# A change to a kernel

A Trainium2 kernel in raw Bass. Each change is traced through the code before it is run; then its result is given, and at the end why.

## The inputs

From the reference program:

~~~python
D_MODEL = 1024
BATCH = 1
SEQ = 256
DEPTH = 2
CTX_LEN = 256
GRID_W = 64
N_MOD = 9
D_FF = 2816
NORM_EPS = 1e-6
RWKV_HEAD = 64
D_RWKV = 3 * D_MODEL // 4
RWKV_HEADS = D_RWKV // RWKV_HEAD
DECAY_RANK = 64
ICLR_RANK = 64
GATE_RANK = 128
DECAY_SCALE = 0.606531
GN_EPS = 64e-5
D_FOURIER = D_MODEL // 4
FOURIER_GROUPS = 4
FOURIER_GROUP = D_FOURIER // FOURIER_GROUPS
D_A_IN = 3 * D_RWKV + DECAY_RANK + ICLR_RANK + GATE_RANK
D_EVEN_IN = D_A_IN + D_FOURIER
D_MIX_EVEN = D_RWKV + D_FOURIER
D_CONV = 3 * D_MODEL // 4
CONV_WIDTH = 31
POOL_WIDTHS = (2, 4, 8, 16)
D_POOL = D_MODEL // 4
POOL_GROUP = D_POOL // len(POOL_WIDTHS)
D_ODD_IN = 2 * D_CONV + D_POOL
D_MIX_ODD = D_CONV + D_POOL
DN_ALPHA = (2.0 * DEPTH) ** 0.25
DN_BETA = (8.0 * DEPTH) ** -0.25
LN_EPS = 1e-5
RG_WIDTH = D_MODEL
RG_BLOCKS = 16
RG_BLOCK = RG_WIDTH // RG_BLOCKS
CONV_W = 4
RG_C = 8.0
GLA_HEADS = 4
GLA_DK = (D_MODEL // 2) // GLA_HEADS
GLA_DV = D_MODEL // GLA_HEADS
GLA_RANK = 16
MLA_V = 128
def setup_inputs(seed=0):
    out = dict(first_inputs(seed))
    for name, value in second_inputs(seed + 1).items():
        if name != "x":
            out[name + "_2"] = value
    return out
def setup_inputs(seed=0):
    import zlib
    import numpy as np
    out = dict(_drawn_inputs(seed))
    spreads = {}
    factors = {'ctx': 3.627,
     'c_ctx': 5.616,
     'e_k_k': 6.907,
     'e_gn_w': 6.038,
     'e_gn_b': 8.0,
     'o_conv_b': 8.0,
     'o_cnorm_g': 4.989,
     'o_pool_scale': 3.985,
     'mod_b_2': 4.684,
     'conv_b_2': 8.0,
     'rg_ba_2': 31.733,
     'rg_bx_2': 8.0,
     'gla_wa2_2': 3.402,
     'gla_ba_2': 8.0,
     'gla_norm_g_2': 8.0,
     'q_norm_g_2': 8.0,
     'kv_norm_g_2': 8.0}
    for name, (base, spread) in spreads.items():
        noise = np.random.default_rng([zlib.crc32(name.encode()), seed]).standard_normal(out[name].shape)
        drawn = base * np.exp(spread * noise) if base else spread * noise
        out[name] = __import__('jax').numpy.asarray(drawn.astype(out[name].dtype))
    for name, factor in factors.items():
        out[name] = (out[name] * factor).astype(out[name].dtype)
    return out
~~~

## The kernel

This version passes the check below. Parts that the changes do not touch are left out, as marked.

~~~python
from contextlib import ExitStack
import numpy as np
import concourse.bass as bass
from concourse import mybir
ALU = mybir.AluOpType
ACT = mybir.ActivationFunctionType
AX = mybir.AxisListType
F32 = mybir.dt.float32
I32 = mybir.dt.int32
P = 128
D = 1024
DT = D // P
S = 256
# ... lines 14 to 18 left out
PRE = 4
# ... lines 20 to 25 left out
HD = 64
# ... lines 27 to 46 left out
def constant_table():
# ... lines 48 to 74 left out
    up = [i[:, None] < i[None, :], i[:, None] > i[None, :]]
# ... lines 76 to 80 left out
        both = np.concatenate([pick(u) for u in up], 1)
# ... lines 82 to 87 left out
    rot = np.zeros((HD, HD))
# ... lines 89 to 113 left out
        self.eng, self.sem, self.n = eng, sem, 0
# ... lines 115 to 121 left out
def build(nc, t, out, table_at, stop=None):
    stop = STOP if stop is None else stop
    with ExitStack() as ctx:
        def sb(name, shape, dt=F32):
            return ctx.enter_context(nc.sbuf_tensor(name, shape, dt))
        def sem(name):
            return ctx.enter_context(nc.semaphore(name))
# ... lines 129 to 140 left out
        MOD = sb("MOD", [P, 5, NMOD * DT])
# ... lines 142 to 144 left out
        PSF = ctx.enter_context(nc.psum_tensor("PS", [P, 8 * 512], F32))
        PS = [PSF[:, 512 * i:512 * (i + 1)] for i in range(8)]
# ... lines 147 to 158 left out
        def tab(name):
            a, n = table_at[name]
            return CT[:, a:a + n]
        def vec(name, i, n=1):
            a = VEC_AT[name] + i
            return VEC[:, a:a + n]
# ... lines 165 to 179 left out
        s_mm = sem("dense_tile_done")
        s_ev = sem("dense_tile_read")
# ... lines 182 to 185 left out
        s_xr = sem("x_ready")
# ... lines 187 to 194 left out
        count = {"w": 0, "t": PRE, "silu": 0, "sums": 0}
        def ffn(gu, down, T, groups, mod, k, scale):
            tiles = 2 if T == S else 4
            sec = dict(kind="ffn", gu=gu.rearrange("(k p) n -> p k n", p=P), down=down.rearrange("(k p) n -> p k n", p=P),
                       T=T, groups=groups, w0=count["w"], t0=count["t"], silu0=count["silu"], per=tiles, mod=mod, k=k,
                       scale=scale)
# ... lines 201 to 208 left out
        def small_ffn(gu, down, groups, mod, k, scale):
            n_ = PAIRS + 4
            sec = dict(kind="small", gu=gu.rearrange("(k p) n -> p k n", p=P), down=down.rearrange("(k p) n -> p k n", p=P),
                       T=S, groups=groups, w0=count["w"], t0=count["t"], n0=count["sums"], i=count["sums"] // n_, mod=mod,
# ... lines 213 to 326 left out
        MST, ARB_A = unit(24), unit(25)
# ... lines 328 to 338 left out
        def bank(t, s, g=0):
# ... lines 340 to 418 left out
        def rwkv_plan():
            w = t["e_w_in"][0].rearrange("(k p) n -> p k n", p=P)
            def front(seq):
                at, end = front_at(seq, count["t"])
                first, middle, last = FRONT[seq]
                tiles = (first + middle + last)[2 * seq:]
                chunks, ends = [], []
                for n_ in FRONT_CHUNKS[seq]:
# ... lines 427 to 429 left out
                    tiles = tiles[n_:]
# ... lines 431 to 461 left out
        def proj_pe(pe, mm, sec, rhs, n_y=None):
# ... lines 463 to 478 left out
        def rwkv_scan_pe(pe, mm, seq):
            lat = seq == 1
            def products(t, s, turn, *pairs):
                for q in range(TQ * t, TQ * (t + 1)):
                    o = slice((q % TQ) * HD, (q % TQ + 1) * HD)
                    for k, (left, right) in enumerate(pairs):
                        for f in range(2):
                            c = slice(q * P + f * HD, q * P + (f + 1) * HD)
                            for g in range(2):
                                x = left(g, f, q) if callable(left) else left[half(g), c]
                                y = right(g, f, q) if callable(right) else right[half(g), c]
                                to = bank(t, s, g)[half(f), o] if turn else bank(t, s, f)[half(g), o]
# ... lines 491 to 609 left out
        def rwkv_pe(pe, mm, ph):
            m = mixers["rwkv"]
            for seq in range(2):
# ... lines 613 to 638 left out
                def up(i):
# ... lines 640 to 666 left out
            for g in range(3):
                mm(PS[g][:, :], tab("half"), YO[:, 2 * g:2 * g + 2, :], start=True, stop=True).then_inc(s_pm, 1)
            pe.wait_ge(s_post, 3)
            for g in range(3):
                mm(PS[3 + g][:, :], tab("half"), PT1[:, 2 * g:2 * g + 2, :], start=True, stop=True).then_inc(s_pm, 1)
# ... lines 672 to 703 left out
        def rwkv_scan_act(act, A, seq, first):
# ... lines 705 to 732 left out
            for n in range(n0, n0 + CH):
# ... lines 734 to 752 left out
                for t in range(NT):
                    act.wait_ge(s_pp[t], e_pe.after(n, "KBT"))
                    A(part(KHT, t), flat(t, 1, 0), ACT.Copy)
                    A(part(BHT, t), flat(t, 1, 1), ACT.Copy, scale=-1.0).then_inc(s_va[t], 1)
# ... lines 757 to 772 left out
        def rwkv_act(act, A, link, ph):
# ... lines 774 to 777 left out
            for seq in range(2):
# ... lines 779 to 781 left out
                def tile(f):
# ... lines 783 to 785 left out
                    if f >= 20:
                        A(U_[:, f - 20], ps, ACT.Copy).then_inc(s_ev, 1)
# ... lines 788 to 791 left out
                    A(target(f), ps, ACT.Copy, scale=MU[:, 0, f:f + 1]).then_inc(s_ev, 1)
                def up(i):
# ... lines 794 to 798 left out
                    A(SG[:, i % 2], PS[idx % 4][:, 0:S], ACT.Sigmoid, bias=vec("e_w0", i)).then_inc(s_ev, 1)
                    act.wait_ge(s_mm, idx + 2)
                    A(KA[d][:, q], PS[(idx + 1) % 4][:, 0:S], ACT.Sigmoid, bias=vec("e_a0", i)).then_inc(s_ev, 1)
# ... lines 802 to 833 left out
            A(CN, PS[3][0:2 * RT, 0:S], ACT.Sqrt, bias=eps["gn"][0:2 * RT], scale=1.0 / HD).then_inc(s_pa, 1)
            for tt in range(2):
                act.wait_ge(s_pm, 11 + tt)
                A(F1[:, tt], PS[1 + tt][:, :].rearrange("p (a b) -> p a b", a=2), ACT.Copy).then_inc(s_pa, 1)
            act.wait_ge(s_pm, 16)
            A(FO, PS[1][:, :].rearrange("p (a b) -> p a b", a=2), ACT.Copy).then_inc(s_pa, 1)
        def rwkv_scan_dve(dve, V, link, seq):
# ... lines 841 to 866 left out
            for n in range(n0, n0 + CH):
# ... lines 868 to 923 left out
                for t in range(NT):
# ... lines 925 to 927 left out
                    to = cols4(MST)[:, qs(t)]
                    V.tensor_tensor(to, outs(t, 1), to, ALU.add).then_inc(s_vd[t], 1)
# ... lines 930 to 939 left out
        def rwkv_keys_pool(pool, seq):
            at = mixers["rwkv"]["pa" if seq == 0 else "pb"]["at"]
            G = nc.gpsimd
            for i in range(2 * RT):
                d, q = divmod(i, RT)
                pool.wait_ge(s_ev, at["up", i] + 2)
# ... lines 946 to 951 left out
        def rwkv_scan_pool(pool, seq):
# ... lines 953 to 987 left out
            for n in range(n0, n0 + CH):
# ... lines 989 to 994 left out
                for name, of, to in (("ETR", ETR, ETI), ("ET2", ET2, ET2I)):
                    for t in range(NT):
                        pool.wait_ge(s_vd[t], e_dve.after(n, name))
                        G.tensor_tensor(cols4(to)[:, qs(t)], cols4(of)[:, qs(t)],
                                        tab("eye64").unsqueeze(1).unsqueeze(1).to_broadcast([P, TQ, 2, HD]), ALU.add)\
# ... lines 1000 to 1007 left out
        def rwkv_dve(dve, V, link, ph):
            m = mixers["rwkv"]
            DS = 0.606531
            link(V.tensor_scalar(MU[:, 0], vec("e_mu", 0, 20), -1.0, 1.0, ALU.mult, ALU.add))
            link(V.tensor_scalar(MU[:, 1], vec("e_mu", 0, 20), 0.5, None, ALU.mult))
            link(V.tensor_scalar(OKA[:, :], vec("e_k_a", 0, RT), -1.0, 1.0, ALU.mult, ALU.add))
# ... lines 1014 to 1019 left out
            for seq in range(2):
# ... lines 1021 to 1035 left out
                def up(i):
                    d, q = divmod(i, RT)
                    dve.wait_ge(s_ev, at["up", i] + 1)
                    link(V.tensor_tensor_scan(TS, tab("reset"), SG[:, i % 2], 0.0, ALU.mult, ALU.add))
# ... lines 1040 to 1042 left out
                    else:
                        link(V.tensor_scalar(P65[:, :, 1:HD + 1], ts4, -DS, None, ALU.mult))
                        V.tensor_tensor(Q_[1][:, q], P65[:, :, HD:HD + 1].to_broadcast([P, 4, HD + 1]), P65,
# ... lines 1046 to 1051 left out
                for i, f in enumerate(middle):
                    tile(f)
                    up(2 * i)
                    up(2 * i + 1)
                dve.wait_ge(s_nr, seq + 1)
                link(V.tensor_scalar(CN, CN, 1e-12, None, ALU.max))
                V.reciprocal(CN, CN).then_inc(s_cn, 1)
                for i, f in enumerate(last):
                    tile(f)
                    if i == 0:
                        dve.wait_ge(s_kd, 12 * (seq + 1))
                        dve.wait_ge(s_kp, 4 * (seq + 1))
                        for q in range(RT):
                            ins = V.scalar_tensor_tensor(K_[:, q], K_[:, q], vec("e_k_k", q),
# ... lines 1066 to 1082 left out
            V.reciprocal(CN, CN).then_inc(s_cn, 1)
            dve.wait_ge(s_pd, 6)
            dve.wait_ge(s_pm, 9)
            for q in range(RT):
                gate = PS[(6, 7, 0)[q // 2]][:, (q % 2) * S:(q % 2 + 1) * S]
                V.scalar_tensor_tensor(YO[:, q], YO[:, q], vec("e_gn_w", q), gate, ALU.mult, ALU.mult)
                ins = V.scalar_tensor_tensor(BON[:, q], BON[:, q], vec("e_gn_b", q), gate, ALU.add, ALU.mult)
# ... lines 1090 to 1098 left out
        def proj_add(dve, V, sec, n_xa=0):
# ... lines 1100 to 1130 left out
        def conv_plan():
# ... lines 1132 to 1138 left out
            m["t1"] = count["t"]
# ... lines 1140 to 1148 left out
        def conv_phases(layer):
# ... lines 1150 to 1152 left out
            def pe1(pe, mm):
# ... lines 1154 to 1156 left out
                for tt in range(2):
                    for g in range(4):
                        h = slice((g % 2) * HD, (g % 2 + 1) * HD)
# ... lines 1160 to 1163 left out
                for f in range(CT_):
# ... lines 1165 to 1170 left out
                    if f == 0:
                        pe.wait_ge(s_cz, 1)
                        for g in range(4):
                            h = slice((g % 2) * HD, (g % 2 + 1) * HD)
# ... lines 1175 to 1179 left out
            def act1(act, A, link):
                def diagonals(f):
                    if f >= 3:
                        act.wait_ge(s_cp, f - 2)
                    for k in range(PTAPS):
                        last = A(DIAG[:, f % 3, k], ident, ACT.Copy, scale=vec("o_conv_w", CT_ * (VTAPS + k) + f))
# ... lines 1186 to 1189 left out
                for i in range(14):
# ... lines 1191 to 1193 left out
                    if i >= 12:
                        ins = A(PQ[:, i - 12], ps, ACT.Copy)
                    elif i % 4 < 2:
                        ins = A(UP[:, f, PAD:PAD + S], ps, ACT.Copy)
# ... lines 1198 to 1201 left out
                for par in range(2):
                    q = QM.rearrange("p t (g two c) -> p t g two c", g=2, two=2)
                    ins = A(q[:, :, :, par], PS[6 + par][:, 0:S].rearrange("p (t g c) -> p t g c", t=2, g=2), ACT.Copy)
# ... lines 1205 to 1207 left out
                for g in range(2):
                    ins = A(ZC[:, 6 + g], PS[5][:, g * S:(g + 1) * S], ACT.Copy, scale=vec("o_pool_scale", g))
# ... lines 1210 to 1212 left out
            def dve1(dve, V, link):
# ... lines 1214 to 1216 left out
                for j in range(CT_ // 2):
# ... lines 1218 to 1221 left out
                    for k in range(VTAPS):
                        for f in (2 * j, 2 * j + 1):
                            u, w = UP[:, f, k:k + S], vec("o_conv_w", CT_ * k + f)
                            if k == 0:
                                dve.wait_ge(s_cu, f + 1)
                                ins = V.tensor_scalar(CO[:, f], u, w, vec("o_conv_b", f), ALU.mult, ALU.add)
# ... lines 1228 to 1238 left out
            for i in range(3):
                two = slice(2 * i, 2 * i + 2)
# ... lines 1241 to 1244 left out
            def pe2(pe, mm):
                out = m["pout"]
                idx = out["t0"]
                for j, (src, tiles) in enumerate(out["chunks"]):
                    c = out["w0"] + j
                    pe.wait_ge(s_w[c % 2], 32 * (c // 2 + 1))
                    for q in tiles:
# ... lines 1252 to 1260 left out
            def act2(act, A, link):
                for i in range(3):
                    act.wait_ge(s_cr, i + 1)
                    for f in (2 * i, 2 * i + 1):
                        last = A(ZC[:, f], CO[:, f], ACT.Silu, scale=vec("o_cnorm_g", f))
                    last.then_inc(s_cz, 1)
            def dve2(dve, V, link):
                dve.wait_ge(s_rs, n_rs)
                link(V.reciprocal(RS[:, 0:S], RS[:, 0:S]))
                for i in range(3):
                    co = CO[:, 2 * i:2 * i + 2]
                    V.tensor_tensor(co, co, RS[:, 0:S].unsqueeze(1).to_broadcast([P, 2, S]), ALU.mult).then_inc(s_cr, 1)
# ... lines 1273 to 1309 left out
        def gla_plan():
# ... lines 1311 to 1316 left out
            m["la"] = count["t"]
            m["rg"] = m["la"] + 4
            count["t"] = m["rg"] + 16
# ... lines 1320 to 1323 left out
            m["t1"] = count["t"]
# ... lines 1325 to 1334 left out
        def norm_scale(A, n_xa, tiles=range(DT)):
            g, b = x_scales[n_xa]
            for j in tiles:
                ins = A(X[:, 0, j], X[:, 0, j], ACT.Identity, bias=0.0 if b is None else b[:, j:j + 1], scale=g[:, j:j + 1])
            if tiles[-1] == DT - 1:
                ins.then_inc(s_xa, 1)
        def gla_phases(layer):
# ... lines 1342 to 1345 left out
            def pe(pe, mm):
# ... lines 1347 to 1355 left out
                pe.wait_ge(s_xr, n_xc)
                for f in range(DT):
                    for g in range(2):
                        pe.wait_ge(s_ev, idx - 3)
                        for b in range(2):
                            h = slice(b * HD, (b + 1) * HD)
# ... lines 1362 to 1385 left out
                def scores():
                    pe.wait_ge(s_xr, n_qk)
                    for h in range(4):
                        for c in range(4):
                            tok = slice(c * HD, (c + 1) * HD)
# ... lines 1391 to 1400 left out
                def states(h):
                    pe.wait_ge(s_ge, G_ST)
                    for par in range(2):
# ... lines 1404 to 1406 left out
                        r = slice(par * HD, (par + 1) * HD)
# ... lines 1408 to 1411 left out
                def output(i):
# ... lines 1413 to 1415 left out
                    v = slice(h * S + q * P, h * S + (q + 1) * P)
# ... lines 1417 to 1453 left out
            def act(act, A, link):
                act.wait_ge(s_xr, n_sp)
                A(SPL[:, 1], SPL[:, 0], ACT.Exp, scale=-1.0).then_inc(s_ga, 1)
# ... lines 1457 to 1460 left out
                for i in range(17):
                    act.wait_ge(s_mm, idx + 1)
                    b = PS[idx % 4][:, 0:S]
                    if i < 8:
                        A(XAP[:, i, 3:S + 3], b, ACT.Copy).then_inc(s_ev, 1)
                    elif i == 8:
                        A(ZA[0:16], b[0:16], ACT.Copy).then_inc(s_ev, 1)
                    elif i < 13:
                        A(QG[:, i - 9], b, ACT.Copy, scale=P ** -0.5).then_inc(s_ev, 1)
                    else:
                        A(KG[:, i - 13], b, ACT.Copy).then_inc(s_ev, 1)
                    idx += 1
                for h in range(4):
                    act.wait_ge(s_mm, idx + 1)
                    A(LA[:, h], PS[idx % 4][:, 0:S], ACT.Identity, bias=vec("gla_ba_2", h)).then_inc(s_ev, 1)
                    idx += 1
                for f in range(DT):
                    for g, (dst, name) in enumerate(((AR_, "rg_ba_2"), (AI, "rg_bx_2"))):
                        act.wait_ge(s_mm, idx + 1)
                        A(dst[:, f], PS[idx % 4][:, 0:S], ACT.Sigmoid, bias=vec(name, f)).then_inc(s_ev, 1)
                        idx += 1
                for i in range(24):
                    act.wait_ge(s_mm, idx + 1)
                    b = PS[idx % 4][:, 0:S]
                    if i < 8:
                        j, tt = i // 2, i % 2
                        A(VTOK[:, tt, j * S:(j + 1) * S], b, ACT.Copy).then_inc(s_ev, 1)
# ... lines 1488 to 1492 left out
                    if i == 0:
# ... lines 1494 to 1496 left out
                        A(DX, DX, ACT.Exp, scale=-1.0).then_inc(s_ga, 1)
                        act.wait_ge(s_ga, 4)
                        A(DX, DX, ACT.Ln, bias=eps["one"]).then_inc(s_ga, 1)
                    elif i == 2:
                        act.wait_ge(s_xr, n_l)
                        A(TH, AR_, ACT.Tanh, scale=-1.0).then_inc(s_ga, 1)
                        act.wait_ge(s_ga, 6)
                        A(AR_, AR_, ACT.Exp).then_inc(s_ga, 1)
                    elif i == 4:
                        act.wait_ge(s_xr, n_be)
                        A(QD, BC, ACT.Exp)
                        A(KI, BC, ACT.Exp, scale=-1.0)
# ... lines 1509 to 1511 left out
                    elif i == 8:
                        act.wait_ge(s_xr, n_th)
# ... lines 1514 to 1518 left out
                    elif i in (19, 20):
                        g = i - 19
                        act.wait_ge(s_gm, G_SQ + g + 1)
                        A(RR[:, 2 * g:2 * g + 2], gbank(G_SQ + g)[:, :].rearrange("p (a b) -> p a b", a=2), ACT.Sqrt,
                          bias=eps["rms2"], scale=1.0 / S).then_inc(s_ga, 1)
            def dve(dve, V, link):
                def say(ins, k):
                    ins.then_inc(s_xr, 1)
                    dve.wait_ge(s_xr, k)
                lam = vec("rg_lam_2", 0, DT)
                link(V.memset(XAP[:, :, 0:3], 0.0))
                say(V.scalar_tensor_tensor(SPL[:, 0], lam, -1.0, lam, ALU.mult, ALU.max), n_sp)
# ... lines 1531 to 1533 left out
                link(V.reciprocal(SPL[:, 3], SPL[:, 3]))
# ... lines 1535 to 1540 left out
                for f in range(DT):
                    ins = V.tensor_scalar(XC[:, f], XAP[:, f, 0:S], vec("conv_w_2", f), vec("conv_b_2", f), ALU.mult,
                                          ALU.add)
                for k in range(1, 4):
                    link(ins)
                    for f in range(DT):
                        ins = V.scalar_tensor_tensor(XC[:, f], XAP[:, f, k:k + S], vec("conv_w_2", DT * k + f), XC[:, f],
                                                     ALU.mult, ALU.add)
                say(ins, n_xc)
# ... lines 1550 to 1552 left out
                say(ins, n_sp2)
                say(V.tensor_tensor(AI, AI, XC, ALU.mult), n_l)
# ... lines 1555 to 1557 left out
                say(V.tensor_scalar(LA, LA, 1.0 / 16.0, None, ALU.mult), n_den)
                for h in range(4):
                    ins = V.tensor_tensor_scan(BC[:, h], tab("reset"), LA[:, h], 0.0, ALU.mult, ALU.add)
                say(ins, n_ls)
                for h in range(4):
                    bc = BC[:, h].rearrange("p (c e) -> p c e", c=4)
                    ins = V.tensor_tensor(DX[:, h].rearrange("p (c e) -> p c e", c=4),
                                          bc[:, :, HD - 1:HD].to_broadcast([P, 4, HD]), bc, ALU.subtract)
                say(ins, n_be)
                dve.wait_ge(s_ga, 6)
                link(V.tensor_scalar(YH, TH, 1.0, None, ALU.add))
                h0, h1 = slice(0, DT // 2), slice(DT // 2, DT)
                link(V.reciprocal(YH[:, h0], YH[:, h0]))
# ... lines 1571 to 1573 left out
                say(V.tensor_tensor(KE, KE, KG, ALU.mult), n_qk)
                link(V.memset(SCO, 0.0))
                link(V.reciprocal(YH[:, h1], YH[:, h1]))
                say(V.scalar_tensor_tensor(TH, TH, 2.0, YH, ALU.mult, ALU.mult), n_th)
# ... lines 1578 to 1584 left out
                for par in range(2):
                    r = slice(par * HD, (par + 1) * HD)
                    for h in range(4):
                        ins = V.scalar_tensor_tensor(sv[r, h, :, par], pv[r, h], 3.0e38,
                                                     tab("incl")[r, 0:HD].unsqueeze(1).to_broadcast([HD, 2, HD]), ALU.min,
# ... lines 1590 to 1613 left out
                link(V.reciprocal(RR, RR))
# ... lines 1615 to 1618 left out
                for i in range(DT):
                    dve.wait_ge(s_ev, m["p2"]["t0"] + DT + i + 1)
                    V.scalar_tensor_tensor(Z16[:, 8 + i], AR_[:, i], vec("gla_norm_g_2", i % 2), Z16[:, 8 + i],
# ... lines 1622 to 1624 left out
        NH = 8
        CQ = region(0, [3, S])
        QN = region(768, [NH, S])
        KN = region(2816, [NH, S])
        QP = region(4864, [NH, S])
        QR = region(6912, [NH, S])
        KP = region(8960, [S])
        KPR = region(9216, [S])
        COS, SIN = region(9472, [S]), region(9728, [S])
        ANG = region(9984, [3, S])
        VM = region(10752, [2, NH * P])
        ZM = region(12800, [NH, S])
        SEEN = [slice(0, P), slice(P, P + S)]
        PEX = spare(512, 3, P + S)
        SDIAG = spare(1664, 2, 2, P)
        PTR = spare(2176, 2, P + S)
        SQM = spare(3584, 3, S)
        MXS = sb("MXS", [P, 3, 6])
        POSI = sb("POSI", [HD, S], I32)
        s_pos = sem("positions_loaded")
        s_ma = sem("mla_scalar_step")
        s_mp = sem("softmax_max_ready")
        s_me = sem("softmax_exp_ready")
        s_mn = sem("softmax_diagonals_ready")
        s_mt = sem("probabilities_copied")
        def mla_plan():
            w = t["odd_w_in_2"][0].rearrange("(k p) n -> p k n", p=P)
            m = dict(p1=proj([(w[:, :, 0:256], [0, 1]), (w[:, :, 256:448], [0, 1])]))
            m["nrm"] = count["t"]
            count["t"] += 2
            m["up"] = proj([(t["w_q_up_2"][0].rearrange("(k p) n -> p k n", p=P), list(range(16))),
                            (t["w_kv_up_2"][0].rearrange("(k p) n -> p k n", p=P), list(range(12)))])
            m["rot"] = count["t"]
            m["att"] = m["rot"] + 5
            count["t"] = m["att"] + 3 * NH
            wo = t["odd_w_out_2"][0].rearrange("(k p) n -> p k n", p=P)
            m["pout"] = proj([(wo[:, :, 256 * j:256 * (j + 1)], [0, 1]) for j in range(4)])
            m["t1"] = count["t"]
            def first(sp):
                sp.dma_start(POSI[:, :], t["positions_2"][0:1, :].to_broadcast([HD, S])).then_inc(s_pos, 16)
            m["p1"]["first"] = first
            m["phases"] = mla_phases
            return m
        def mla_phases(layer):
            m = mixers["mla"]
            n_y, n_xa = n["y"], n["xa"]
            n_ang, n_lat, n_lat2, n_rope, n_rest = [bump("x") for _ in range(5)]
            order = ["s0", "s1"]
            for h in range(NH):
                order += [f"s{h + 2}"] * (h + 2 < NH) + [f"t{h}"] + [f"v{h - 1}"] * (h > 0)
            order += [f"v{NH - 1}"]
            def done(what, h):
                return m["att"] + order.index(f"{what}{h}") + 1
            def pe(pe, mm):
                proj_pe(pe, mm, m["p1"], lambda i: lambda k: Y[:, k, 0:S], n_y)
                idx = m["nrm"]
                pe.wait_ge(s_ev, idx)
                for g, tiles in enumerate(((0, 1), (2,))):
                    for q in tiles:
# ... lines 1684 to 1696 stand in the diff
                        for k in range(2):
                            last = mm(PS[idx % 4][0:m_, 0:S], wq[:, k, 192 * h + off:192 * h + off + m_], CQ[:, k],
                                      start=(k == 0), stop=(k == 1))
                        last.then_inc(s_mm, 1)
                        idx += 1
                c += 1
                pe.wait_ge(s_w[c % 2], 32 * (c // 2 + 1))
                pe.wait_ge(s_xr, n_lat2)
                wk = wide(c, 1, 2048)[:, 0].rearrange("p (h two n) -> p h two n", h=NH, two=2)
                for h in range(NH):
                    pe.wait_ge(s_ev, idx - 3)
                    mm(PS[idx % 4][:, 0:S], wk[:, h, 0], CQ[:, 2], start=True, stop=True).then_inc(s_mm, 1)
                    idx += 1
                for tt in range(2):
                    for g in range(2):
                        pe.wait_ge(s_ev, idx - 3)
                        mm(PS[idx % 4][:, :].rearrange("p (h n) -> p h n", h=4), CQ[:, 2, tt * P:(tt + 1) * P],
# ... lines 1714 to 1729 stand in the diff
                    if h >= 3:
                        pe.wait_ge(s_me, 2 * (h - 2))
                    bank = PS[h % 3]
                    for qt in range(2):
                        q = slice(qt * P, (qt + 1) * P)
                        keys = slice(0, (qt + 1) * P)
                        mm(bank[:, SEEN[qt]], QN[:, h, q], KN[:, h, keys], start=True, stop=False)
                        mm(bank[:, SEEN[qt]], QP[0:HD, h, q], KP[0:HD, keys], start=False, stop=False)
                        last = mm(bank[:, 2 * qt * P:(2 * qt + 1) * P], ident, tab("causal"), start=False, stop=True)
                    last.then_inc(s_mm, 1)
                def turned(h):
# ... lines 1741 to 1744 left out
                    for part in range(3):
                        o = slice(part * P, (part + 1) * P)
                        last = mm(bank[:, o], PEX[:, h % 3, o], SDIAG[:, h % 2, min(part, 1)], start=True, stop=True)
                    last.then_inc(s_mm, 1)
                def values(h):
                    pe.wait_ge(s_mt, h + 1)
                    if h >= 2:
                        pe.wait_ge(s_ev, m["att"] + 3 * (h - 1))
# ... lines 1753 to 1763 left out
                        values(h - 1)
                values(NH - 1)
                pe.wait_ge(s_ev, m["pout"]["t0"])
                proj_pe(pe, mm, m["pout"], lambda i: lambda k: ZM[:, k])
            def act(act, A, link):
                norm_scale(A, n_xa)
                act.wait_ge(s_xr, n_ang)
                A(COS[0:HD], COS[0:HD], ACT.Sin)
                A(SIN[0:HD], SIN[0:HD], ACT.Sin).then_inc(s_ma, 1)
                A(ANG[0:HD, 2, 0:1], eps["one"][0:HD], ACT.Sqrt)
                idx = m["p1"]["t0"]
# ... lines 1775 to 1781 stand in the diff
                    idx += 1
                for g in range(2):
                    act.wait_ge(s_mm, idx + 1)
# ... lines 1785 to 1799 stand in the diff
                        i -= 8
                        A(VM[:, i // 2, (i % 2) * 512:(i % 2 + 1) * 512], PS[idx % 4][:, :], ACT.Copy)\
                            .then_inc(s_ev, 1)
                    idx += 1
                def exps(h):
                    act.wait_ge(s_mp, h + 1)
                    if h >= 3:
                        act.wait_ge(s_mm, done("t", h - 3))
                    for qt in range(2):
                        A(PEX[:, h % 3, SEEN[qt]], PS[h % 3][:, SEEN[qt]], ACT.Exp, bias=MXS[:, h % 3, qt:qt + 1],
                          accum_out=MXS[:, h % 3, 2 + qt:3 + qt]).then_inc(s_me, 1)
                exps(0)
                exps(1)
                for h in range(NH):
                    if h + 2 < NH:
                        exps(h + 2)
                    if h:
                        act.wait_ge(s_mm, done("v", h - 1))
                        A(ZM[:, h - 1], PS[6 + (h - 1) % 2][:, 0:S], ACT.Copy).then_inc(s_ev, 3)
                act.wait_ge(s_mm, done("v", NH - 1))
                A(ZM[:, NH - 1], PS[6 + (NH - 1) % 2][:, 0:S], ACT.Copy).then_inc(s_ev, 3)
            def dve(dve, V, link):
                def say(ins, k):
                    ins.then_inc(s_xr, 1)
                    dve.wait_ge(s_xr, k)
                dve.wait_ge(s_pos, 16)
                h64 = slice(0, HD)
                link(V.tensor_copy(SIN[h64], POSI[:, :]))
                link(V.tensor_scalar(SIN[h64], SIN[h64], tab("freq")[h64], None, ALU.mult))
                link(V.tensor_scalar(COS[h64], SIN[h64], 1.0 / TWO_PI, 12582912.0, ALU.mult, ALU.add))
                link(V.tensor_scalar(COS[h64], COS[h64], -12582912.0, None, ALU.add))
                link(V.scalar_tensor_tensor(SIN[h64], COS[h64], -6.28125, SIN[h64], ALU.mult, ALU.add))
                link(V.scalar_tensor_tensor(SIN[h64], COS[h64], -(TWO_PI - 6.28125), SIN[h64], ALU.mult, ALU.add))
                link(V.tensor_scalar(COS[h64], SIN[h64], np.pi / 2, None, ALU.add))
                link(V.tensor_scalar(ANG[h64, 2], COS[h64], np.pi, -TWO_PI, ALU.is_gt, ALU.mult))
# ... lines 1835 to 1862 stand in the diff
                def maxima(h):
                    dve.wait_ge(s_mm, done("s", h))
                    if h >= 3:
                        dve.wait_ge(s_mn, h - 2)
                    for qt in range(2):
                        ins = V.tensor_reduce(MXS[:, h % 3, qt:qt + 1], PS[h % 3][:, SEEN[qt]], AX.X, ALU.max,
                                              negate=True)
                    ins.then_inc(s_mp, 1)
                def diagonals(h):
                    dve.wait_ge(s_me, 2 * h + 2)
                    link(V.reciprocal(MXS[:, h % 3, 4:6], MXS[:, h % 3, 2:4]))
                    if h >= 2:
# ... lines 1875 to 1927 left out
        def sum_squares(T, scale, e, centred=False):
            seqs = T // S
            for i in range(PIECES):
                ks = slice(DT // PIECES * i, DT // PIECES * (i + 1))
# ... lines 1932 to 1935 left out
            add("root", T, scale, e, bump("ns"), n["y"], n["x"], bank)
            return bump("rs")
        def x_waits(k=DT, n_x=None):
            n_x = n["x"] if n_x is None else n_x
            left = 7 * ((DT - k) // 2) if done_t[1] else DT - k
            return ([(s_ev, done_t[0] - left)] if done_t[0] > PRE else [(s_x, 16)]) + ([(s_xr, n_x)] if n_x else [])
        done_t = [PRE, False]
        def norm(layer, k, T, of=None):
# ... lines 1944 to 1947 left out
            add("rms", layer, 3 * k, T, n_rs, vec("norm_g", 24 * layer + 8 * k, 8), bump("y"), n["nx"])
# ... lines 1949 to 1953 left out
        def deepnorm(at, then, of=None):
# ... lines 1955 to 1961 left out
            g, b = vec("ln_g_2", at, DT), vec("ln_b_2", at, DT)
# ... lines 1963 to 1973 left out
        def program():
# ... lines 1975 to 1991 left out
            x_scales[bump("xa")] = (vec("final_g", 0, DT), None)
            add("layer_norm", n_rs, vec("final_g", 0, DT), None, (2, 0), bump("y"), n["nx"])
# ... lines 1994 to 2008 left out
        def _(sp):
# ... lines 2010 to 2016 left out
            for i, name in enumerate(("c", "c_ctx")):
                sp.dma_start(CB[:, i], t[name].to_broadcast([P, D])).then_inc(s_cb, 16)
# ... lines 2019 to 2033 left out
            def load_down(sec, j, u):
                c = sec["w0"] + PAIRS + u
                for g in range(2):
                    ks = slice(g * PAIRS, (g + 1) * PAIRS)
                    sp.dma_start(wide(c, FT)[:, ks], sec["down"][:, ks, bass.ds(j * (2 * P), 2 * P)])\
                      .then_inc(s_w[c % 2], 16)
            for sec in plan:
# ... lines 2041 to 2063 left out
                else:
                    if "first" in sec:
                        sec["first"](sp)
                    for j, (src, tiles) in enumerate(sec["chunks"]):
# ... lines 2068 to 2070 left out
                        ns = slice(0, n)
                        halves = [(slice(0, kt // 2), ns), (slice(kt // 2, kt), ns)] if kt > 1 else \
                            [(slice(0, 1), slice(0, n // 2)), (slice(0, 1), slice(n // 2, n))]
# ... lines 2074 to 2079 left out
            for i in range(PIECES):
                ks = slice(DT // PIECES * i, DT // PIECES * (i + 1))
# ... lines 2082 to 2085 left out
        def _(pool):
# ... lines 2087 to 2101 left out
            pool.dma_start(C2_ROWS, t["c_2"].to_broadcast([P, D])).then_inc(s_c2, 16)
# ... lines 2103 to 2109 left out
            for i, name in enumerate(("c", "c_2")):
                pool.dma_start(CB[:, i], t[name].to_broadcast([P, D])).then_inc(s_c2, 16)
# ... lines 2112 to 2117 left out
        def _(pe):
# ... lines 2119 to 2253 left out
            def total(T, src, kt, n_sq, n_rs, to):
                if n_rs:
                    pe.wait_ge(s_rs, n_rs)
                for k in range(kt):
                    if k % (kt // len(n_sq)) == 0:
                        pe.wait_ge(s_sq, n_sq[k // (kt // len(n_sq))])
                    last = mm(to[:, 0:T], ones, src[:, k, 0:T], start=(k == 0), stop=(k == kt - 1))
# ... lines 2261 to 2290 left out
        def _(act):
# ... lines 2292 to 2310 left out
            def small_ffn(sec, n_xa):
                fd0 = sec["fd0"]
                for u in range(PAIRS):
# ... lines 2314 to 2316 left out
                    A(halves(C1), both_banks(BX), ACT.Copy).then_inc(s_fa, 1)
# ... lines 2318 to 2328 left out
                for d in range(4):
# ... lines 2330 to 2332 left out
                    A(C1[:, 0:HT], block_bank(BX, 0), ACT.Copy).then_inc(s_fa, 1)
# ... lines 2334 to 2339 left out
            def root(T, scale, e, n, n_y, n_x, bank):
# ... lines 2341 to 2343 left out
                if n_x:
                    act.wait_ge(s_xr, n_x)
                A(RS[:, 0:T], bank[:, 0:T], ACT.Sqrt, bias=eps[e], scale=scale).then_inc(s_rs, 1)
            def modulated(src, layer, k, n_nx):
                sh = MOD[:, layer, 8 * k:8 * (k + 1)] if k is not None else GS[:, 1]
                for i in range(PIECES):
                    act.wait_ge(s_nx, n_nx - PIECES + 1 + i)
                    for j in range(i * DT // PIECES, (i + 1) * DT // PIECES):
                        ins = A(Y[:, j, src], (Y[:, j, src] if k is not None else X[:, 0, j]), ACT.Identity,
                                bias=sh[:, j:j + 1], scale=GS[:, int(src.start > 0), j:j + 1])
                    ins.then_inc(s_y, 1)
            def rms(layer, k, T, n_rs, g, n_y, n_nx):
                if T > S:
                    modulated(slice(S, 2 * S), 4, k, n_nx)
                else:
                    modulated(slice(0, S), layer, k, n_nx)
            def layer_norm(n_rs, g, b, then, n_y, n_nx):
                if then:
                    modulated(slice(0, S), None, None, n_nx)
                    return
                for i in range(PIECES):
                    act.wait_ge(s_nx, n_nx - PIECES + 1 + i)
                    for j in range(i * DT // PIECES, (i + 1) * DT // PIECES):
                        ins = A(X[:, 0, j], X[:, 0, j], ACT.Identity, bias=b[:, j:j + 1], scale=g[:, j:j + 1])
# ... lines 2368 to 2370 left out
            A(SC[:, 0, :], vec("c", 0, DT), ACT.Silu)
            A(SC[:, 1, :], vec("c_ctx", 0, DT), ACT.Silu).then_inc(s_sc, 1)
# ... lines 2373 to 2397 left out
        def _(dve):
# ... lines 2399 to 2437 left out
            def bias(layer):
                return vec("ada_b", MT * layer, MT) if layer < 2 else vec("mod_b_2", MT * (layer - 2), MT)
# ... lines 2440 to 2455 left out
            def ffn(sec):
# ... lines 2457 to 2463 left out
                for u in range(PAIRS):
                    n_ = sec["groups"][u]
                    for q in range(2):
# ... lines 2467 to 2472 left out
                        up = PS[(idx + 1) % 4][:, :] if per == 4 else PS[idx % 4][:, S:2 * S]
                        V.tensor_tensor(H[:, f, 0:T], SIL[:, q, 0:T], up, ALU.mult).then_inc(s_ev, per // 2)
# ... lines 2475 to 2653 left out
            def center(n_ns, n_x):
                dve.wait_ge(s_ns, n_ns)
                kt = DT // PIECES
                for i in range(PIECES):
                    x = X[:, 0, kt * i:kt * (i + 1)]
                    V.scalar_tensor_tensor(x, NORM_PS[:, 0:S].unsqueeze(1).to_broadcast([P, kt, S]), -1.0 / D, x,
                                           ALU.mult, ALU.add).then_inc(s_xr, 1)
                dve.wait_ge(s_xr, n_x)
            def layer_norm(n_rs, g, b, then, n_y, n_nx):
                if then:
                    layer, k = then
                    scale, sh = MOD[:, layer, 8 * (k + 1):8 * (k + 2)], MOD[:, layer, 8 * k:8 * (k + 1)]
# ... lines 2666 to 2713 left out
    both = np.stack([np.asarray(inputs[name]).reshape(S, DT, P) for name in ("x", "ctx")])
# ... lines 2715 to 2729 left out
~~~

## The check

Each version is built for the chip and then run in the instruction-level simulator with its race detector on. The run must end, and the outputs must be finite and agree with the reference within bounds. A version can fail by a data race, a semaphore race, a deadlock, NaN or inf, wrong values, a read of memory that it has not written, or a refusal by the build. The simulator fills memory that was never written with NaN and refuses most reads of bytes that still belong to an earlier tile. The race detector takes semaphore waits and drains, with what follows from them, as order. Queue order serves between TensorE's matmuls and transposes, except in the row-tile case below; on another engine it does not order a compute instruction's write after an earlier compute instruction's read, whatever the distance. It also counts as data races, when nothing orders them, two engines on one PSUM bank and 32-partition quadrant, reads included; two matmuls from different row tiles of one tiling mode into one bank and quadrant; and two Pool instructions in which different Q7 cores both read or both write the same 16 partitions, the cores being counted from each operand's start partition. A wait on an engine's compute instruction covers its earlier compute instructions. Most reads of SBUF or PSUM bytes last written under another tensor's name are refused, padding included.

## Change 1, to the kernel above

~~~diff
--- before.py
+++ after.py
@@ -1684,13 +1684,11 @@
                         last = mm(PS[idx % 4][:, 0:S], ones, SQM[:, q], start=(q == tiles[0]), stop=(q == tiles[-1]))
                     last.then_inc(s_mm, 1)
                     idx += 1
-                pe.wait_ge(s_xr, n_lat)
                 sec = m["up"]
                 c = sec["w0"]
                 pe.wait_ge(s_w[c % 2], 32 * (c // 2 + 1))
                 wq = wide(c, 2, 1536)
                 idx = sec["t0"]
-                pe.wait_ge(s_ev, idx)
                 for part, (off, m_) in enumerate(((0, P), (P, HD))):
                     for h in range(NH):
                         pe.wait_ge(s_ev, idx - 3)
@@ -1714,16 +1712,14 @@
                            wk[:, 4 * g:4 * g + 4, 1], start=True, stop=True).then_inc(s_mm, 1)
                         idx += 1
                 pe.wait_ge(s_ev, idx)
+                mm(PS[idx % 4][0:HD, 0:S], tab("rot")[0:HD], KP[0:HD], start=True, stop=True).then_inc(s_mm, 1)
+                idx += 1
                 for g in range(4):
                     pe.wait_ge(s_ev, idx - 3)
                     mm(PS[idx % 4][0:HD, :], tab("rot")[0:HD], QP[0:HD, 2 * g:2 * g + 2], start=True, stop=True)\
                         .then_inc(s_mm, 1)
                     idx += 1
-                pe.wait_ge(s_ev, idx - 3)
-                mm(PS[idx % 4][0:HD, 0:S], tab("rot")[0:HD], KP[0:HD], start=True, stop=True).then_inc(s_mm, 1)
-                idx += 1
                 pe.wait_ge(s_xr, n_rope)
-                pe.wait_ge(s_ev, idx)
                 def scores(h):
                     if h == 2:
                         pe.wait_ge(s_xr, n_rest)
@@ -1775,7 +1771,7 @@
                 for i in range(4):
                     act.wait_ge(s_mm, idx + 1)
                     if i < 3:
-                        A(CQ[:, i], PS[idx % 4][:, 0:S], ACT.Copy)
+                        A(CQ[:, i], PS[idx % 4][:, 0:S], ACT.Copy, scale=vec("q_norm_g_2", i) if i < 2 else 1.0)
                         A(SQM[:, i], PS[idx % 4][:, 0:S], ACT.Square).then_inc(s_ev, 1)
                     else:
                         A(KP[0:HD], PS[idx % 4][0:HD, 0:S], ACT.Copy).then_inc(s_ev, 1)
@@ -1785,15 +1781,11 @@
                     A(ANG[:, g], PS[idx % 4][:, 0:S], ACT.Sqrt, bias=eps["rms2"], scale=1.0 / (256, 128)[g])\
                         .then_inc(s_ev, 1)
                     idx += 1
-                for i in range(16):
-                    act.wait_ge(s_mm, idx + 1)
-                    if i < 8:
-                        A(QN[:, i], PS[idx % 4][:, 0:S], ACT.Copy, scale=192 ** -0.5).then_inc(s_ev, 1)
-                    else:
-                        A(QP[0:HD, i - 8], PS[idx % 4][0:HD, 0:S], ACT.Copy, scale=192 ** -0.5).then_inc(s_ev, 1)
-                    idx += 1
+                idx += 16
                 for i in range(12):
                     act.wait_ge(s_mm, idx + 1)
+                    if i == 0:
+                        act.wait_ge(s_ev, idx)
                     if i < 8:
                         A(KN[:, i], PS[idx % 4][:, 0:S], ACT.Copy).then_inc(s_ev, 1)
                     else:
@@ -1835,28 +1827,40 @@
                 link(V.tensor_tensor(COS[h64], COS[h64], ANG[h64, 2], ALU.add))
                 link(V.tensor_scalar(COS[h64], COS[h64], 3.1415925, -3.1415925, ALU.min, ALU.max))
                 say(V.tensor_scalar(SIN[h64], SIN[h64], 3.1415925, -3.1415925, ALU.min, ALU.max), n_ang)
-                for g, tiles, k in ((0, (0, 1), n_lat), (1, (2,), n_lat2)):
-                    dve.wait_ge(s_ev, m["up"]["t0"] - 1 + g)
-                    link(V.reciprocal(ANG[:, g], ANG[:, g]))
-                    for i in tiles:
-                        ins = V.scalar_tensor_tensor(CQ[:, i], CQ[:, i], vec("kv_norm_g_2", 0) if g else vec("q_norm_g_2", i),
-                                                     ANG[:, g], ALU.mult, ALU.mult)
-                    say(ins, k)
+                idx = m["up"]["t0"]
+                dve.wait_ge(s_ev, idx)
+                say(V.reciprocal(ANG[:, 0], ANG[:, 0]), n_lat)
+                for i in range(16):
+                    if i == 4:
+                        link(V.reciprocal(ANG[:, 1], ANG[:, 1]))
+                        say(V.scalar_tensor_tensor(CQ[:, 2], CQ[:, 2], vec("kv_norm_g_2", 0), ANG[:, 1], ALU.mult, ALU.mult),
+                            n_lat2)
+                    dve.wait_ge(s_mm, idx + 1)
+                    if i < 8:
+                        to, r = QN[:, i], slice(0, P)
+                    else:
+                        to, r = QP[h64, i - 8], h64
+                    V.scalar_tensor_tensor(to, PS[idx % 4][r, 0:S], 192 ** -0.5, ANG[r, 0], ALU.mult, ALU.mult)\
+                        .then_inc(s_ev, 1)
+                    idx += 1
                 dve.wait_ge(s_ma, 1)
                 idx = m["rot"]
-                for g in range(4):
-                    dve.wait_ge(s_mm, idx + 1)
-                    V.tensor_tensor(QR[h64, 2 * g:2 * g + 2], PS[idx % 4][h64, :].rearrange("p (a b) -> p a b", a=2),
+                dve.wait_ge(s_mm, idx + 1)
+                link(V.tensor_tensor(KPR[h64], PS[idx % 4][h64, 0:S], SIN[h64], ALU.mult))
+                link(V.tensor_tensor(KP[h64], KP[h64], COS[h64], ALU.mult))
+                V.tensor_tensor(KP[h64], KP[h64], KPR[h64], ALU.add).then_inc(s_ev, 1)
+                def rotated(g):
+                    i = idx + 1 + g
+                    dve.wait_ge(s_mm, i + 1)
+                    V.tensor_tensor(QR[h64, 2 * g:2 * g + 2], PS[i % 4][h64, :].rearrange("p (a b) -> p a b", a=2),
                                     SIN[h64].unsqueeze(1).to_broadcast([HD, 2, S]), ALU.mult).then_inc(s_ev, 1)
-                    idx += 1
-                dve.wait_ge(s_mm, idx + 1)
-                V.tensor_tensor(KPR[h64], PS[idx % 4][h64, 0:S], SIN[h64], ALU.mult).then_inc(s_ev, 1)
-                idx += 1
-                dve.wait_ge(s_ev, idx)
-                link(V.tensor_tensor(KP[h64], KP[h64], COS[h64], ALU.mult))
-                V.tensor_tensor(KP[h64], KP[h64], KPR[h64], ALU.add)
+                rotated(0)
                 for heads, k in ((slice(0, 2), n_rope), (slice(2, NH), n_rest)):
                     of = QP[h64, heads]
+                    if heads.start:
+                        for g in range(1, 4):
+                            rotated(g)
+                    dve.wait_ge(s_ev, idx + 2 + 3 * (heads.start > 0))
                     link(V.tensor_tensor(of, of, COS[h64].unsqueeze(1).to_broadcast([HD, heads.stop - heads.start, S]),
                                          ALU.mult))
                     say(V.tensor_tensor(of, of, QR[h64, heads], ALU.add), k)
~~~

### Trace

1. The hunks in order.
 - PE, up projection: drops `pe.wait_ge(s_xr, n_lat)` and `pe.wait_ge(s_ev, idx)` ahead of the `wq` products, which read CQ[:, 0:2].
 - PE, rotation: the KP product moves ahead of the four QP products (banks idx % 4). Two waits go, among them `pe.wait_ge(s_ev, idx)` after `n_rope`.
 - ACT, p1: the copies to CQ[:, 0] and CQ[:, 1] take `scale=vec("q_norm_g_2", i)`.
 - ACT, up: the 16 q tiles are no longer evacuated here; `idx += 16`, and a wait on s_ev comes before the 12 kv tiles.
 - DVE: takes the 16 q tiles, multiplying by ANG[:, 0]. KP's rotation comes first, `rotated(0)` precedes n_rope, and `rotated(1..3)` fall between n_rope and n_rest.

2. Is CQ[:, 0:2] ordered before the `wq` products without n_lat? ACT writes CQ[:, i] and then SQM[:, i] with `.then_inc(s_ev, 1)`. PE ran `pe.wait_ge(s_ev, idx)` with idx = m["nrm"] before the sums, and that covers all four p1 evacuations, the CQ copies included. CQ[:, 2] is rewritten by DVE, and PE still waits n_lat2 before reading it. ACT squares PS rather than CQ, so the sum of squares stays free of the gain. This closes.

3. Is the arithmetic the same? The gain is per latent channel, a partition of CQ, and is now applied by ACT with a [P, 1] scale, a form also printed with `MU[:, 0, f:f + 1]`. The reciprocal root is per token, on the free axis, identical on all partitions since `ones` sums it, so it commutes with the projection. DVE computes PS * 192 ** -0.5 * ANG[r, 0]. For QP, r is h64 on all three operands. Only one tensor input lies in PSUM, which the Trainium skill's PSUM page permits. It closes.

4. Do two engines now mix increments of s_ev? Let U = m["up"]["t0"]; nrm = U - 2, rot = U + 28.
 - DVE waits s_ev >= U before its first increment, so both ACT nrm evacuations are in. Its 16 increments carry s_ev from U to U + 16.
 - ACT at i == 0 has idx = U + 16 and waits s_ev >= U + 16, then raises it to U + 28.
 - PE waits s_ev >= rot before the KP product. DVE's next increment needs s_mm >= rot + 1, so it follows ACT's last.
 - Rotation: KP's add gives rot + 1, rotated(0) gives rot + 2, rotated(3) gives rot + 5 = att.
 - ACT's first `then_inc(s_ev, 3)` needs done("v", 0), which on PE comes after s2. Scores for h == 2 wait n_rest, after rotated(3). Increments therefore never interleave.

5. Does PE's bank reuse hold in the up phase? The first tile, U, waits s_ev >= U - 3, meaning tile U - 4 has been read. A middle tile, U + 8, waits U + 5, which DVE supplies after its tile 4. Before tile 4 DVE says n_lat2, which needs ANG[:, 1] and CQ[:, 2], already there. Tile U + 16 waits n_lat2 and U + 13. No cycle appears.

6. Do the rotation products hold among themselves? KP goes to bank rot % 4. The QP products are tiles rot + 1 to rot + 4. Tile rot + 4 shares KP's bank and waits s_ev >= rot + 1, signalled by KP's add after DVE read that bank. DVE rewrites KP after s_mm >= rot + 1, so PE has read it. QP heads 0 and 1 are rewritten after s_mm >= rot + 2, reached by the product that reads those heads. QR reads wait s_ev >= rot + 2 and rot + 5. These close.

7. Is KP final before the scores? Its add precedes the n_rope instruction on DVE, and a wait on n_rope covers earlier DVE instructions. That closes for the SBUF operand.

8. What covers the PSUM banks the scores take? `bank = PS[h % 3]`, so s0 writes bank 0 and s1 writes bank 1 on all 128 partitions, with `start=True`. `order` starts with s0 and s1. The waits printed inside `scores` are n_rest at h == 2 and s_me at h >= 3, neither applying to h = 0 or 1. The last preceding wait is `pe.wait_ge(s_xr, n_rope)`. Before the change n_rope followed all four QR products on DVE, and `pe.wait_ge(s_ev, idx)` also demanded every rotation tile read.
 In the new DVE order n_rope follows KP's tile and rotated(0) only; tiles rot + 2, rot + 3 and rot + 4 are read afterwards by `rotated(1)` to `rotated(3)`, on partitions 0 to 63.

9. Can the residue of rot spare banks 0 and 1? The three unread tiles occupy every one of the four banks except (rot + 1) % 4.
 - (rot + 1) % 4 = 0: bank 1 still holds tile rot + 2, and s1 hits it.
 - (rot + 1) % 4 = 1: bank 0 holds tile rot + 4, and s0 hits it.
 - 2 or 3: both banks 0 and 1 are unread.
 So at least one score product writes a bank whose rotated QP tile DVE has yet to read, whatever the omitted tile counts are.

10. Does anything else order that read before the write? PE's own wait for tile rot + 4 is s_ev >= rot + 1, satisfied by KP's add alone. DVE issues rotated(1) after waiting on n_rope itself, so PE is released by the same value at which DVE begins the remaining reads. The s_ev increments of rotated(1..3) are awaited by DVE, and n_rest is awaited by PE at s2 only. PE queue order orders the rotation write against the score write but not DVE's read. The Trainium skill's PSUM page has a TensorE write beside a VectorE read in one bank and quadrant as a collision. Lines 1753 to 1763 include the opening of the attention loop and are left out; no printed line supplies a wait.

11. Weighing: the q path, the s_ev counts and the in-place KP and QP updates all close. The scores for heads 0 and 1 overwriting unread rotation banks stays open for every residue of rot, and is unordered on any schedule. Wrong QR values for later heads could follow as well, but the detector would meet the unordered PSUM access first. The forecast is a data race in PSUM between PE's first scores and DVE's `rotated(1..3)`.

Verdict before the run: it fails with a data race (chance of passing: 5 in 100).

### Result

The version failed with a data race.

~~~text
PsumBankConflict: PSUM bank conflict (core 0): DVE READ(PS) and the earlier PE WRITE(PS) both use PSUM bank 0, partitions 0-31, and nothing orders them: the earlier instruction is PE instruction #12310 and engine DVE is only synchronized with PE instructions through #12302.
Prior Instruction I-15382 :  PE Matmult out=[dt.float32@PS_set+256:[[4096, 128], [1, 128]]] in=[dt.float32@CT_set+1544:[[2512, 128], [1, 128]], dt.float32@CT_set:[[2512, 128], [1, 128]]] start_tensor_calc=False stop_tensor_calc=True tile_size=(128, 128) tile_position=(0, 0)  update:S[dense_tile_done]++1
Current Instruction I-24423 : DVE TensorTensor wait:S[dense_tile_done]>=905 out=[dt.float32@ARENA_set+7424:[[16384, 64], [1, 512]]] in=[dt.float32@PS_set:[[4096, 64], [1, 512]], dt.float32@ARENA_set+9728:[[16384, 64], [0, 2], [1, 256]]] op=AluOpType.mult  update:S[dense_tile_read]++1
~~~

## Trying a fix

Steps 8 to 10 found it. Output 7424 is QR + 512, so the DVE read is `rotated(1)`; 905 makes its tile 904, bank 0, and rot 902. PE #12310 is s0's causal product. Heads 0 and 1 need waits for rot + 3 and rot + 4.

~~~diff
--- before.py
+++ after.py
@@ -1722,4 +1722,6 @@
                 pe.wait_ge(s_xr, n_rope)
                 def scores(h):
+                    if h < 2:
+                        pe.wait_ge(s_ev, m["rot"] + 3 + h)
                     if h == 2:
                         pe.wait_ge(s_xr, n_rest)
~~~

Tile 904 in bank 0 is read before count rot + 3, tile 905 in bank 1 before rot + 4; tile 906 in bank 2 stays covered by n_rest. DVE needs only products already issued for those reads, so no cycle arises, and it alone raises s_ev there. The offsets rest on rot % 4 being 2, which the message fixes. The remaining risk is a fault elsewhere in the change that the first one hid. Chance of passing: 90 in 100.

The patched version passed the check.

The run confirms that waits on s_ev for rot + 3 and rot + 4 order the reads before s0 and s1, and that no further fault hid behind the first; the patched version was not run on a chip. It cures the fault and leaves `rotated(3)` free to overlap those scores. It gives up only the overlap of s0 and s1 with `rotated(1)` and of s1 with `rotated(2)`. The second wait was not tested alone.

## Why change 1 failed

The deciding rule is the check's: two engines on one PSUM bank and 32-partition quadrant need an order between them. Before the change, n_rope came after all four QR products on DVE, and `pe.wait_ge(s_ev, idx)` behind it demanded the same reads. A chip can be harmed too, if the two accesses overlap in time: the Trainium skill's PSUM page measures a TensorE write against a VectorE read as `PSUM_COLLISION` with wrong data, and s0 could also overwrite an unread tile.

The trace in hindsight. The trace's forecast was right, and steps 8 to 10 decided it. The message fixes the residue at (rot + 1) % 4 = 3, the last case of step 9, and settles the doubt over left-out lines in step 10: nothing there orders the reported pair.
Step 11 is too wide in "DVE's `rotated(1..3)`": tile rot + 4 lies in bank 2, which PE first writes among the scores at s2, behind `pe.wait_ge(s_xr, n_rest)`, so only `rotated(1)` and `rotated(2)` race. No run shows the `rotated(2)` pair; the patched version orders it as well.

To carry over. When a signal is moved earlier past reads of shared PSUM banks, list every bank still unread at that signal and check that the engine it releases touches none of them in the same quadrants before some wait covers the read, above all where a second wait on the reads is deleted with it.
